# A change to a kernel

A Trainium2 kernel in Tile for eight cores. Each change is traced through the code before it is run; then its result is given, and at the end why.

## The inputs

From the reference program:

~~~python
D_MODEL = 1024
BATCH = 1
SEQ = 1024
DEPTH = 1
D_CONV = D_MODEL
CONV_K = 3
HEAD_DIM = 64
N_HEADS = 16
N_KV_HEADS = 4
GROUP = N_HEADS // N_KV_HEADS
D_ATTN = N_HEADS * HEAD_DIM
D_KV = N_KV_HEADS * HEAD_DIM
WINDOW = 128
BLOCK = 128
ROT_DIM = HEAD_DIM // 4
ROPE_THETA = 500000.0
ATTN_SCALE = 1.0 / math.sqrt(HEAD_DIM)
NEG_INF = -1e30
D_FF = ((8 * D_MODEL // 3 + 255) // 256) * 256
EPS = 1e-5
IN_WIDTHS = (D_CONV, D_CONV, D_CONV, D_ATTN, D_KV, D_KV, D_MODEL, D_MODEL)
N_IN = sum(IN_WIDTHS)
SPLIT_POINTS = tuple(int(v) for v in np.cumsum(IN_WIDTHS)[:-1])
kernel_name = "hybrid_gated_conv_swa_sink_block"
_drawn_inputs = setup_float32
def setup_float32(seed: int = 0) -> dict:
    key = jax.random.key(0)
    ks = jax.random.split(key, 13)
    f32 = jnp.float32
    def w(k, shape, fan_in):
        return jax.random.normal(k, shape, f32) * (fan_in ** -0.5)
    def gain(k, shape):
        return 1.0 + 0.05 * jax.random.normal(k, shape, f32)
    return {
        "x": jax.random.normal(ks[0], (BATCH, SEQ, D_MODEL), f32),
        "g_mix": gain(ks[1], (DEPTH, D_MODEL)),
        "w_in": w(ks[2], (DEPTH, D_MODEL, N_IN), D_MODEL),
        "conv_w": w(ks[3], (DEPTH, CONV_K, D_CONV), CONV_K),
        "attn_sinks": 0.5 * jax.random.normal(ks[4], (DEPTH, N_HEADS), f32),
        "w_conv_out": w(ks[5], (DEPTH, D_CONV, D_MODEL), D_CONV),
        "w_attn_out": w(ks[6], (DEPTH, D_ATTN, D_MODEL), D_ATTN),
        "w_o": w(ks[7], (DEPTH, D_MODEL, D_MODEL), D_MODEL),
        "g_ffn": gain(ks[8], (DEPTH, D_MODEL)),
        "w_gate_up": w(ks[9], (DEPTH, D_MODEL, 2 * D_FF), D_MODEL),
        "w_down": w(ks[10], (DEPTH, D_FF, D_MODEL), D_FF),
        "g_final": gain(ks[11], (D_MODEL,)),
    }
def setup_float32(seed=0):
    import zlib
    import numpy as np
    out = dict(_drawn_inputs(seed))
    spreads = {}
    factors = {'attn_sinks': 8.0}
    for name, (base, spread) in spreads.items():
        noise = np.random.default_rng([zlib.crc32(name.encode()), seed]).standard_normal(out[name].shape)
        drawn = base * np.exp(spread * noise) if base else spread * noise
        out[name] = __import__('jax').numpy.asarray(drawn.astype(out[name].dtype))
    for name, factor in factors.items():
        out[name] = (out[name] * factor).astype(out[name].dtype)
    return out
def setup_inputs():
    return {k: jnp.asarray(v).astype(jnp.bfloat16) for k, v in setup_float32(0).items()}
~~~

## The kernel

This version passes the check below. Parts that the changes do not touch are left out, as marked.

~~~python
import math
import numpy as np
import ml_dtypes
from concourse import mybir, bass
from concourse.masks import make_identity
from concourse.libnrt import (
    PhysicalAddress,
    get_dma_mask_from_physical,
    logical_to_physical_core_id,
)
AF = mybir.ActivationFunctionType
ALU = mybir.AluOpType
BF = mybir.dt.bfloat16
F32 = mybir.dt.float32
EPS = 1e-5
DFF = 2816
HF = DFF // 2
NT = HF // 128
def input_shard_spec():
    return {
        "x": (None, ("core_a", "core_b"), None),
        "conv_w": (None, None, "hbm"),
        "attn_sinks": (None, "hbm"),
        "w_down": (None, "hbm", None),
    }
# ... lines 26 to 47 left out
def kernel(tc, ins, outs):
# ... lines 49 to 53 left out
    SYNC = mybir.DependencyInfo(mybir.DependencyClass.Sync, mybir.DependencyReason.DATA)
    loads = []
    depth = [4]
    def load(dst, src):
        d = tc.keep_in_program_order(nc.sync.dma_start(out=dst, in_=src))
        n = depth[0]
        if len(loads) >= n:
            tc.add_manual_dep(d.ins, loads[-n].ins.name, SYNC, reason="queue depth")
        loads.append(d)
        return d
    import contextlib
    with contextlib.ExitStack() as st:
# ... lines 66 to 68 left out
        psp = st.enter_context(tc.tile_pool(name="ps", bufs=8, space=bass.MemoryType.PSUM))
        def ps(dtype=F32):
            n = 512 if dtype == F32 else 1024
            return psp.tile([128, n], dtype, name="pst", tag="ps")
        def sb(shape, dtype=BF, name=None):
            return pool.tile(shape, dtype, name=name)
        def w8(shape):
            return w8p.tile(shape, BF, name="w8", tag="w8")
        X = ins["x"][0]
        xAB = sb([128, 2, 1024], name="xAB")
        xA, xB = xAB[:, 0], xAB[:, 1]
        vec = sb([8, 128], name="vec")
        nc.sync.dma_start(out=xA, in_=X[0:128, :])
        nc.scalar.dma_start(out=vec[:], in_=ins["g_mix"][0].rearrange("(a b) -> a b", b=128))
        nc.scalar.dma_start(out=xB, in_=X[128:256, :])
        pid = nc.sync.partition_id()
        h = pid % 2
        kv = sb([128, 3, 512], name="kv")
        uhr = sb([128, 4, 2], name="uhr")
# ... lines 88 to 120 left out
        def fill(n, w=512):
            p = ps()
            for _ in range(n):
                keep(nc.tensor.matmul(p[:, 0:w], lhsT=zz[:, 0:128], rhs=zz[:, 0:w], start=True, stop=True))
# ... lines 125 to 130 left out
        W = ins["w_in"][0].rearrange("(k p) n -> p k n", p=128)
        def seg(name, off, size, pieces):
            t = w8([128, 8, size]) if size == 512 else sb([128, 8, size], name=name)
            w = size // pieces
            def go(i):
                m = 4 if pieces > 1 else 8
                for k0 in range(0, 8, m):
                    load(
                        t[:, k0 : k0 + m, i * w : (i + 1) * w],
                        W[:, k0 : k0 + m, bass.ds(h * size + (off + i * w), w)],
                    )
            return t, go
# ... lines 143 to 150 left out
        def go_q(i, ks_=slice(0, 8)):
            load(
                wq[:, ks_, i * 256 : (i + 1) * 256],
                W[:, ks_, bass.ds(h * 512 + (3072 + i * 256), 256)],
            )
# ... lines 156 to 163 left out
        def go_kv(k0):
            load(wkv[:, k0 : k0 + 4, :], W[:, k0 : k0 + 4, bass.ds(h * 128 + 4096, 384)])
        go_kv(0)
        go_kv(4)
        load(cst1[:], cst1_d[bass.ds(pid * 128, 128), :])
        load(cst0[:], cst0_d[:, :])
        go_cx(0)
# ... lines 171 to 179 left out
        def mid_w(name, m):
            src = ins[name][0].rearrange("(k p) n -> p k n", p=128)
            res = []
            for half in range(2):
                t = w8([128, 4, 1024])
                for k in range(0, 4, m):
                    k0 = half * 4 + k
                    load(t[:, k : k + m, :], src[:, k0 : k0 + m, :])
                res.append(t)
            return lambda k, lo, n: res[k // 4][:, k % 4, lo : lo + n]
# ... lines 190 to 194 left out
        GU = ins["w_gate_up"][0].rearrange("(k p) n -> p k n", p=128)
# ... lines 196 to 235 left out
        def turn(n, xt):
            pp = [ps(BF), ps(BF)]
            pv = [p[:].rearrange("p (a b) -> p a b", b=128) for p in pp]
            rows = slice(n * 128, (n + 1) * 128)
            for k in range(8):
                keep(nc.tensor.transpose(pv[k // 5][:, k % 5, :], xt[:, k * 128 : (k + 1) * 128], ident))
            keep(nc.vector.tensor_tensor(
                hU[:, 0:5, rows], pv[0][:, 0:5], gv[:, 0:5].unsqueeze(2).to_broadcast([128, 5, 128]), op=ALU.mult,
            ))
            for k in range(5, 8):
                keep(nc.scalar.mul(hU[:, k, rows], pv[1][:, k - 5, :], gv[:, k : k + 1]))
        def squares(n, xt):
            j0 = rot.tile([128, 512], BF, name="junk", bufs=1)
            j1 = rot.tile([128, 512], BF, name="junkv", bufs=1)
            keep(nc.scalar.activation(j0[:], xt[:, 0:512], AF.Square, scale=1.0 / 32, accum_out=ms[:, 0, n : n + 1]))
            keep(nc.vector.tensor_tensor_reduce(
                out=j1[:], in0=xt[:, 512:1024], in1=xt[:, 512:1024], scale=1.0 / 1024, scalar=EPS,
                op0=ALU.mult, op1=ALU.add, accum_out=ms[:, 1, n : n + 1],
            ))
# ... lines 255 to 274 left out
        def norm_h(i):
            k = 2 * i
            keep(nc.vector.tensor_tensor(
                hT[:, k : k + 2, :], hU[:, k : k + 2, :], rb[:].unsqueeze(1).to_broadcast([128, 2, 256]),
                op=ALU.mult,
            ))
# ... lines 281 to 283 left out
        def arms():
            for arm in tc.SwitchCoreId([mybir.EngineType.Pool], n=128):
                ph = int(arm) % 128
                yield ph, ph % 2, PhysicalAddress.from_phys(ph), PhysicalAddress.from_phys(ph ^ 1)
        def spread(src, dst, sem):
            for ph, hh, me, peer in arms():
                for b, to in ((1 - hh, peer), (hh, me)):
                    cc.remote_dma(
                        dst[:, 4 * hh : 4 * hh + 4, :].rearrange("p a b -> p (a b)"),
                        src[:, b].rearrange("p a b -> p (a b)"),
                        remote_sem=cc.sems[sem], pid=to.pnc, routing_id=to.rid, dma_engine_mask=0xFFFF,
                    )
            cc.wait_inc(cc.sems[sem], 32, acquire=[dst[:]])
        def to_peer(pairs, sem):
            for ph, hh, me, peer in arms():
                for src, dst in pairs:
                    cc.remote_dma(
                        dst, src, remote_sem=cc.sems[sem], pid=peer.pnc, routing_id=peer.rid,
                        dma_engine_mask=0xFFFF,
                    )
            cc.wait_inc(cc.sems[sem], 16 * len(pairs), acquire=[dst for _, dst in pairs])
        def to_next(src, dst, sem):
            for arm in tc.SwitchCoreId([mybir.EngineType.Pool], n=256):
# ... lines 307 to 314 left out
                cc.remote_dma(
                    dst, src, remote_sem=cc.sems[sem], pid=to.pnc, routing_id=to.rid, dma_engine_mask=mask
                )
            cc.wait_inc(cc.sems[sem], 8, acquire=[dst])
        qr = sb([128, 4, 256], name="qr")
        C = cst1[:, 0:256].rearrange("p (b r) -> p b r", b=2)
        S = cst1[:, 256:512].rearrange("p (b r) -> p b r", b=2)
        def rope_mm(src):
            p2 = ps()
            keep(nc.tensor.matmul(p2[:, 0:256], lhsT=perm, rhs=src, start=True, stop=True))
            return p2
        def rope(dst, src, p2):
            t2 = rot.tile([128, 2, 128], BF, name="ropet")
            keep(nc.vector.tensor_tensor(t2[:], p2[:, 0:256].rearrange("p (b r) -> p b r", b=2), S, op=ALU.mult))
            keep(nc.vector.tensor_tensor(dst, src.rearrange("p (b r) -> p b r", b=2), C, op=ALU.mult))
            keep(nc.vector.tensor_tensor(dst, dst, t2[:], op=ALU.add))
        tq = [sq[:, 2 * j : 2 * j + 2, :] for j in range(4)]
        def rope_t(j, p2):
            keep(nc.vector.tensor_tensor(tq[j], p2[:, 0:256].rearrange("p (b r) -> p b r", b=2), S, op=ALU.mult))
        def rope_c(j):
            dst = qr[:, j, :].rearrange("p (b r) -> p b r", b=2)
            nc.gpsimd.tensor_tensor(dst, qbs[j][:].rearrange("p (b r) -> p b r", b=2), C, op=ALU.mult)
            keep(nc.vector.tensor_tensor(dst, dst, tq[j], op=ALU.add))
        def q_mm(p, j, rows, mid=None, ks_=range(8)):
            for k in ks_:
                if mid and k == 6:
                    mid()
                keep(nc.tensor.matmul(
                    p[:, rows], lhsT=wq[:, k, j * 128 : (j + 1) * 128], rhs=hU[:, k, rows],
                    start=(k == 0), stop=(k == 7),
                ))
        def q_proj(j, p=None):
            if p is None:
                p = ps()
                q_mm(p, j, slice(0, 256))
            qb = sb([128, 256], name=f"qb{j}")
            keep(nc.scalar.copy(qb[:], p[:, 0:256]))
            return qb
        cxs = [sb([128, 256], name=f"cxs{i}") for i in range(2)]
        def conv_cx(t):
            p = ps()
            for k in range(8):
                keep(nc.tensor.matmul(
                    p[:, 0:256], lhsT=wcx[:, k, t * 128 : (t + 1) * 128], rhs=hT[:, k, :],
                    start=(k == 0), stop=(k == 7),
                ))
            keep(nc.scalar.copy(cxs[t % 2][:], p[:, 0:256]))
        qp = [ps(), ps()]
        for rows in (slice(0, 128), slice(128, 256)):
# ... lines 364 to 395 left out
        keep(nc.tensor.matmul(p[:, 0:256], lhsT=swap, rhs=kv[:, 1:3, 0:128], start=True, stop=True))
        keep(nc.scalar.copy(kv[:, 1:3, 128:256], p[:, 0:256].rearrange("p (b r) -> p b r", b=2)))
        to_next(kv[:, 2, 0:256], kv[:, 0, 0:256], 13)
        to_next(kv[:, 2, 256:512], kv[:, 0, 256:512], 14)
# ... lines 400 to 423 left out
        class Head:
            def __init__(self, j):
                self.j = j
                self.tt = [None, None]
                self.mx = rot.tile([128, 4], F32, name="mx", bufs=4)
                self.es = rot.tile([128, 4], F32, name="es", bufs=4)
                self.sm = rot.tile([128, 4], F32, name="sm", bufs=4)
                self.pr = rot.tile([128, 4, 256], BF, name="pr", bufs=4)
# ... lines 432 to 444 left out
            def maxes(self, e, only=None):
                j, mx = self.j, self.mx
                sk = nsink[:, 2 * j + e : 2 * j + e + 1]
                for b in (0, 1) if only is None else (only,):
                    if b == 0:
                        self.tt[e] = rot.tile([128, 2, 256], F32, name="tt", bufs=3)
                    keep(nc.vector.tensor_tensor_reduce(
                        out=self.tt[e][:, b, :], in0=self.pp[e][:, b * 256 : (b + 1) * 256],
                        in1=mask[:, b, :], scale=-1.0, scalar=sk,
                        op0=ALU.add, op1=ALU.min, accum_out=mx[:, 2 * e + b : 2 * e + b + 1],
                    ))
            def sink(self):
                keep(nc.vector.tensor_tensor(
                    self.es[:].rearrange("p (e b) -> p e b", e=2),
                    self.mx[:].rearrange("p (e b) -> p e b", e=2),
                    nsink[:, 2 * self.j : 2 * self.j + 2].unsqueeze(2).to_broadcast([128, 2, 2]),
                    op=ALU.subtract,
                ))
            def exps(self, e):
                for b in range(2):
                    i = 2 * e + b
                    keep(nc.scalar.activation(
                        self.pr[:, i, :], self.tt[e][:, b, :], AF.Exp, bias=self.mx[:, i : i + 1], scale=-1.0,
                        accum_out=self.sm[:, i : i + 1],
                    ))
                if e == 1:
                    keep(nc.scalar.activation(self.es[:], self.es[:], AF.Exp))
            def total(self):
                keep(nc.vector.tensor_tensor(self.sm[:], self.sm[:], self.es[:], op=ALU.add))
            def inv(self):
                keep(nc.vector.reciprocal(self.sm[:], self.sm[:]))
            def norm(self):
                pr, sm = self.pr, self.sm
                for i in (0, 2):
                    keep(nc.vector.tensor_scalar(pr[:, i, :], pr[:, i, :], sm[:, i : i + 1], None, op0=ALU.mult))
                keep(nc.scalar.mul(pr[:, 1, :], pr[:, 1, :], sm[:, 1:2]))
                nc.gpsimd.tensor_tensor(pr[:, 3, :], pr[:, 3, :], sm[:, 3:4].to_broadcast([128, 256]), op=ALU.mult)
            def turn(self):
                self.tp = p = ps(BF)
                for i in range(4):
                    for kb_ in range(2):
                        n = 2 * i + kb_
                        keep(nc.tensor.transpose(
                            p[:, n * 128 : (n + 1) * 128], self.pr[:, i, kb_ * 128 : (kb_ + 1) * 128], ident
                        ))
            def turned(self):
                self.pT = pT = rot.tile([128, 8, 128], BF, name="pT")
                keep(nc.vector.tensor_copy(pT[:].rearrange("p a b -> p (a b)"), self.tp[:]))
            def values(self):
                j = self.j
                self.o = o = ps()
                for b in range(2):
                    for kb_ in range(2):
                        keep(nc.tensor.matmul(
                            o[:, b * 256 : (b + 1) * 256],
                            lhsT=kv[:, b + kb_, 256 + 128 * (j // 2) : 384 + 128 * (j // 2)],
                            rhs=self.pT[:, 2 * b + kb_ : 2 * b + kb_ + 5 : 4, :],
                            start=(kb_ == 0), stop=(kb_ == 1),
                        ))
            def done(self):
                ov = self.o[:].rearrange("p (b e r) -> p b e r", b=2, e=2)
                for e in range(2):
                    r = slice(64 * e, 64 * e + 64)
                    keep(nc.scalar.copy(att[r, :, self.j, :], ov[r, :, e, :]))
        us = [sb([128, 258], name=f"u{i}") for i in range(2)]
        for i in range(2):
# ... lines 511 to 513 left out
        class Conv:
            def __init__(self, t):
                self.t = t
            def mm(self, w, t0=None):
                t = self.t
                p = ps()
                for k in range(8):
                    keep(nc.tensor.matmul(
                        p[:, 0:256], lhsT=w[:, k, t * 128 : (t + 1) * 128], rhs=hT[:, k, :],
                        start=(k == 0), stop=(k == 7),
                    ))
                return p
            def cx(self):
                self.pcx = self.mm(wcx)
            def cxs(self):
                keep(nc.scalar.copy(cxs[self.t % 2][:], self.pcx[:, 0:256]))
            def cc(self):
                self.pcc = self.mm(wcc)
            def cb(self):
                self.pcb = self.mm(wcb)
            def u(self):
                t = self.t
                u = us[t % 2]
                keep(nc.vector.tensor_tensor(u[:, 2:258], self.pcc[:, 0:256], cxs[t % 2][:], op=ALU.mult))
                nc.gpsimd.tensor_copy(uhs[:, t, :], u[:, 256:258])
            def tap(self, i):
# ... lines 540 to 542 left out
                if i == 0:
                    self.y = y = rot.tile([128, 256], BF, name="y")
# ... lines 545 to 553 left out
            def done(self):
                t = self.t
                keep(nc.vector.tensor_scalar(cbh[:, t, :], self.pcb[:, 0:2], 0.5, None, op0=ALU.mult))
                keep(nc.vector.scalar_tensor_tensor(
                    cy[:, :, t, :], in0=self.pcb[:, 0:256].rearrange("p (b r) -> p b r", b=2), scalar=0.5,
                    in1=self.y[:].rearrange("p (b r) -> p b r", b=2), op0=ALU.mult, op1=ALU.mult,
                ))
        def conv_halo():
            d = sb([128, 4, 2], F32, name="uhd")
            e = sb([128, 4], F32, name="uhe")
            keep(nc.vector.tensor_tensor(d[:], uhr[:], cvw[:, 0:4].unsqueeze(2).to_broadcast([128, 4, 2]), op=ALU.mult))
            keep(nc.vector.tensor_tensor(e[:], uhr[:, :, 1], cvw[:, 4:8], op=ALU.mult))
            keep(nc.vector.tensor_tensor(d[:, :, 0], d[:, :, 0], e[:], op=ALU.add))
            keep(nc.vector.scalar_tensor_tensor(d[:], in0=d[:], scalar=flag[:], in1=cbh[:], op0=ALU.mult, op1=ALU.mult))
            keep(nc.vector.tensor_tensor(cy[:, 0, :, 0:2], cy[:, 0, :, 0:2], d[:], op=ALU.add))
        def gates(w, t, p=None, es=range(2)):
            if p is None:
                p = ps()
            for e in es:
                for k in range(8):
                    keep(nc.tensor.matmul(
                        p[:, e * 256 : (e + 1) * 256], lhsT=w[:, k, (t + e) * 128 : (t + e + 1) * 128],
                        rhs=hT[:, k, :], start=(k == 0), stop=(k == 7),
                    ))
            return p
        def tanh(p, dst, t):
            keep(nc.scalar.activation(
                dst[:, :, t : t + 2, :], p[:].rearrange("p (t b r) -> p b t r", t=2, b=2), AF.Tanh, scale=0.5
            ))
        H = [Head(j) for j in range(4)]
        V = [Conv(t) for t in range(4)]
# ... lines 585 to 720 left out
        for b in range(2):
            m2 = rot.tile([128, 512], BF, name="m2")
# ... lines 723 to 729 left out
        for half in range(2):
            for b in range(2):
                for oo in range(4):
                    o = b * 4 + oo
                    reg = px[b][:, oo * 128 : (oo + 1) * 128]
                    for kk in range(4):
                        nc.tensor.matmul(
                            reg, lhsT=Wo(half * 4 + kk, o * 128, 128), rhs=mg[half][:, kk, :],
                            start=False, stop=(half == 1 and oo == 3 and kk == 3),
                        )
        for b in range(2):
# ... lines 741 to 752 left out
        for b in range(2):
            nc.scalar.copy(
                x2T[:, b * 4 : b * 4 + 4, 0:128], px[b][:].rearrange("p (a r) -> p a r", a=4),
            )
        rc = sb([128, 1], F32, name="rc")
        dgo = sb([128, 128], F32, name="dgo")
        def stats():
            p = ps()
            for k in range(8):
                nc.tensor.matmul(p[:, 0:1], lhsT=sq[:, k, :], rhs=ones[:, 0:1], start=(k == 0), stop=(k == 7))
            nc.vector.tensor_scalar(rc[:], p[:, 0:1], EPS, None, op0=ALU.add)
            nc.gpsimd.tensor_tensor(rc[:], rc[:], nhalf[:, 0:1], op=ALU.pow)
            nc.vector.tensor_scalar(dgo[:], ident, rc[:], None, op0=ALU.mult)
        def stats2():
            p = ps()
            nc.tensor.matmul(p[:, 0:128], lhsT=onesf[:], rhs=dgo[:], start=True, stop=True)
            nc.vector.tensor_copy(rsB[:, 0:4:3, :], p[:, 0:128].rearrange("p (s r) -> p s r", s=2))
            to_peer([(rsB[:, 0], rsB[:, 1]), (rsB[:, 3], rsB[:, 2])], 5)
        aT = [sb([128, NT, 128], name=f"aT{P}") for P in range(2)]
        def gu(i, dst, rhs):
            for e, w in enumerate((Wg, Wu)):
                for k in range(8):
                    nc.tensor.matmul(dst(e), lhsT=w(k, i), rhs=rhs(k), start=(k == 0), stop=(k == 7))
        def ffn_act(t, s_in, dsts):
            sl = rot.tile([128, 256], BF, name="ffs", bufs=3)
            sv = sl[:].rearrange("p (a r) -> p a r", a=2)
            nc.scalar.activation(sv, t(0), AF.Silu)
            for n, d in enumerate(dsts):
                nc.vector.tensor_tensor(d, sv[:, n, :], t(1)[:, n, :], op=ALU.mult)
        def wide(i):
            p = ps()
            v = p[:].rearrange("p (e s r) -> p e s r", e=2, s=4)
            gu(i, lambda e: v[:, e, 0:4:3, :], lambda k: xs[:, 0:4:3, k, :])
            return v
        def wide2(i, v, then):
            gu(i, lambda e: v[:, e, 1:3, :], lambda k: xs[:, 1:3, k, :])
            if then:
                then()
            t = rot.tile([128, 2, 2, 128], BF, name="fft", bufs=3)
            nc.vector.tensor_tensor(
                t[:].rearrange("p e a r -> p e (a r)"), v.rearrange("p e s r -> p e (s r)"),
                rsB[:].rearrange("p s r -> p (s r)").unsqueeze(1).to_broadcast([128, 2, 256]), op=ALU.mult,
            )
            ffn_act(lambda e: t[:, e], 2, [aT[0][:, i, :], aT[1][:, i, :]])
        def narrow(P, i, mids=(None, None)):
            p = ps()
            v = p[:].rearrange("p (a e r) -> p a e r", a=2, e=2)
            for n in range(2):
                gu(
                    i + n, lambda e: v[:, n, e, :].rearrange("p (s r) -> p s r", s=2),
                    lambda k: xs[:, 2 * P : 2 * P + 2, k, :],
                )
            if mids[0]:
                mids[0]()
            pin = keep if mids[0] else (lambda x: x)
            t = rot.tile([128, 2, 2, 128], BF, name="fft", bufs=3)
            pin(nc.vector.tensor_tensor(
                t[:].rearrange("p a e r -> p (a e) r"), p[:].rearrange("p (a r) -> p a r", a=4),
                rsB[:, 2 * P : 2 * P + 2, :].rearrange("p s r -> p (s r)").unsqueeze(1).to_broadcast([128, 4, 128]),
                op=ALU.mult,
            ))
            sl = rot.tile([128, 2, 128], BF, name="ffs", bufs=3)
            pin(nc.scalar.activation(sl[:], t[:, :, 0, :], AF.Silu))
            if mids[1]:
                mids[1]()
            pin(nc.vector.tensor_tensor(aT[P][:, i : i + 2, :], sl[:], t[:, :, 1, :], op=ALU.mult))
        AHEAD = 5
        pf = []
        for i in range(AHEAD - 1):
            pf.append(wide(i))
            if i == 1:
                stats()
        x2r = sb([128, 1024], name="x2r")
        p = ps(BF)
        for k in range(8):
            nc.tensor.transpose(p[:, k * 128 : (k + 1) * 128], x2T[:, k, 0:128], ident)
        nc.vector.tensor_copy(x2r[:], p[:])
        for i in range(AHEAD):
            if i == 2:
                pf.append(wide(AHEAD - 1))
            wide2(i, pf[i], stats2 if i == 0 else None)
        dgf = hT[:, :, 0:128]
        nc.gpsimd.tensor_tensor(
            dgf, ident.unsqueeze(1).to_broadcast([128, 8, 128]),
            cvw[:, 20:28].unsqueeze(2).to_broadcast([128, 8, 128]), op=ALU.mult,
        )
        epsb = sb([128, 1], F32, name="epsb")
        nc.gpsimd.memset(epsb[:], EPS)
        pz = xA
        yb = xB
        own = (slice(0, 64), slice(64, 128))
        CH = (((0, 512), (512, 512)),)
        zt = w8p.tile([128, 1024], BF, name="zt", tag="w8")
        wt = w8p.tile([128, 1024], BF, name="wt", tag="w8")
        def down(P):
            po = [ps() for _ in CH[P]]
            def mm(i, c):
                lo, n = CH[P][c]
                j, off = divmod(lo, 512)
                nc.tensor.matmul(
                    po[c][:, 0:n], lhsT=aT[P][:, i, :], rhs=Wd(i, j)[:, off : off + n],
                    start=(i == 0), stop=(i == NT - 1),
                )
            def copy_z(c):
                lo, n = CH[P][c]
                r = own[1 - P]
                if c == 0:
                    nc.vector.tensor_copy(pz[r, lo : lo + n], po[c][r, 0:n])
                else:
                    nc.scalar.copy(pz[r, lo : lo + n], po[c][r, 0:n])
            def send_z(lo, n, sem):
                to_peer([(pz[own[1 - P], lo : lo + n], rz[own[P], lo : lo + n])], sem)
            for i in range(NT):
                for c in range(len(po)):
                    mm(i, c)
            for c in range(len(po)):
                copy_z(c)
            send_z(0, 1024, 6)
            return po
        def store(P, cs, ks_, after=None):
            with tc.If(pid == 0):
                store_(P, cs, ks_, after)
        def store_(P, cs, ks_, after=None):
            d = nc.sync.dma_start(
                out=out[0].rearrange("(k s p) n -> s p k n", s=2, p=64)[P][:, ks_, cs],
                in_=outF[own[P], ks_, cs],
            )
            if after is not None:
                tc.add_manual_dep(d.ins, after.ins.name, SYNC, reason="let the sums go first")
        def final(P, po):
            r = own[P]
            sst = sb([128, 4], F32, name=f"sst{P}")
            rsf = sb([128, 1], F32, name=f"rsf{P}")
            def gain(lo, n):
                cs = slice(lo, lo + n)
                keep(nc.vector.tensor_tensor(wt[r, cs], zt[r, cs], gfin[r, cs], op=ALU.mult))
            def own_sum(c):
                lo, n = CH[P][c]
                cs = slice(lo, lo + n)
                keep(nc.vector.tensor_tensor(zt[r, cs], po[c][r, 0:n], x2r[r, cs], op=ALU.add))
            def add(c):
                lo, n = CH[P][c]
                cs = slice(lo, lo + n)
                keep(nc.vector.tensor_tensor(zt[r, cs], zt[r, cs], rz[r, cs], op=ALU.add))
            def square_v(c):
                lo, n = CH[P][c]
                cs = slice(lo, lo + n)
                junk = rot.tile([128, 512], BF, name="junkv", bufs=1)
                keep(nc.vector.tensor_tensor_reduce(
                    out=junk[r, 0:n], in0=zt[r, cs], in1=zt[r, cs], scale=1.0 / 1024,
                    scalar=EPS, op0=ALU.mult, op1=ALU.add, accum_out=sst[r, c : c + 1],
                ))
            def square(c):
                lo, n = CH[P][c]
                cs = slice(lo, lo + n)
                junk = rot.tile([128, 512], BF, name="junk", bufs=1)
                keep(nc.scalar.activation(
                    junk[r, 0:n], zt[r, cs], AF.Square, scale=1.0 / 32, accum_out=sst[r, c : c + 1]
                ))
            def scaled(lo, n):
                cs = slice(lo, lo + n)
                keep(nc.vector.tensor_scalar(yb[r, cs], wt[r, cs], rsf[r], None, op0=ALU.mult))
            def close0():
                keep(nc.vector.tensor_tensor(rsf[r], sst[r, 0:1], sst[r, 1:2], op=ALU.add))
                nc.gpsimd.tensor_tensor(rsf[r], rsf[r], nhalf[r, 0:1], op=ALU.pow)
            return own_sum, add, square, square_v, gain, close0, scaled
        ALL = tuple(range(8))
        def send_y(src, rows, pieces, groups, also=None):
            for arm in tc.SwitchCoreId([mybir.EngineType.Pool], n=256):
                lg = arm.logical
                k = lg % 8
                phys = [
                    logical_to_physical_core_id(lg - k + s, arm.node_id_4, trn_type="TRN2") for s in range(8)
                ]
                masks = [get_dma_mask_from_physical(p, phys[0]) for p in phys]
                to = PhysicalAddress.from_phys(phys[0])
                for runs, sem in pieces:
                    if any(k in ranks for ranks in runs):
                        for g in range(groups):
                            w = 1024 // groups
                            cc.remote_dma(
                                outF[rows, k, g * w : (g + 1) * w], src(g), remote_sem=cc.sems[sem],
                                pid=to.pnc, routing_id=to.rid, dma_engine_mask=masks[k],
                            )
                if also:
                    src2, dst2, sem2 = also
                    peer = PhysicalAddress.from_phys(arm.pa.phys ^ 1)
                    cc.remote_dma(
                        dst2, src2, remote_sem=cc.sems[sem2], pid=peer.pnc, routing_id=peer.rid,
                        dma_engine_mask=0xFFFF,
                    )
                if k == 0:
                    for runs, sem in pieces:
                        tot = sum(bin(masks[s]).count("1") for ranks in runs for s in ranks) * groups
                        cc.wait_inc(
                            cc.sems[sem], tot, acquire=[outF[rows, ranks[0] : ranks[-1] + 1, :] for ranks in runs]
                        )
            if also:
                cc.wait_inc(cc.sems[also[2]], 16, acquire=[also[1]])
        out_v = out[0].rearrange("(k s p) n -> s p k n", s=2, p=64)[1]
        pzT, zT = [mg[b][:].rearrange("p a r -> p (a r)") for b in range(2)]
        rzT = attF[:, 0:4, :].rearrange("p a r -> p (a r)")
        class Last:
            def __init__(self, s, r0, n, groups, cuts):
                self.s, self.r0, self.n, self.groups = s, r0, n, groups
                self.v = {}
                for fs in cuts:
                    nf = fs.stop - fs.start
                    v = ps()[:, 0 : 2 * n * nf].rearrange("p (f e r) -> p f e r", f=nf, e=2)
                    self.v[fs.start, fs.stop] = v
                    for f in range(nf):
                        self.v[fs.start + f] = v[:, f]
                at = slice(8 * r0, 8 * (r0 + n))
                self.pz, self.rz, self.z = [t[:, at].rearrange("p (f r) -> p f r", f=8) for t in (pzT, rzT, zT)]
                self.q = sq[:, :, 64 * s : 64 * s + n]
                self.p = slice(0, n if groups == 1 else 32 * groups)
                self.y = (xA, xB)[s][self.p, 0 : 1024 // groups]
                self.sd = sb([128, 1], F32, name=f"sd{s}")
            def mm1(self, i, f, start, stop):
                keep(nc.tensor.matmul(
                    self.v[f], lhsT=Wd(i, f // 4)[:, (f % 4) * 128 : (f % 4 + 1) * 128],
                    rhs=aT[1][:, i, :].rearrange("p (e r) -> p e r", e=2)[:, :, self.r0 : self.r0 + self.n],
                    start=start, stop=stop,
                ))
            def mm(self, f):
                for i in range(NT):
                    self.mm1(i, f, i == 0, i == NT - 1)
            def mm_all(self):
                for i in range(NT):
                    for f in range(8):
                        self.mm1(i, f, i == 0 and f == 0, i == NT - 1 and f == 7)
            def copy(self, fs):
                return keep(nc.scalar.copy(self.pz[:, fs], self.v[fs.start, fs.stop][:, :, 0]))
            def pair(self, fs):
                return [t[:, fs].rearrange("p f r -> p (f r)") for t in (self.pz, self.rz)]
            def send(self, fs, sem):
                to_peer([self.pair(fs)], sem)
            def own_sum(self, fs):
                keep(nc.vector.tensor_tensor(
                    self.z[:, fs], self.v[fs.start, fs.stop][:, :, 1], x2T[:, fs, 64 + self.r0 : 64 + self.r0 + self.n], op=ALU.add
                ))
            def add(self, fs):
                keep(nc.vector.tensor_tensor(self.z[:, fs], self.z[:, fs], self.rz[:, fs], op=ALU.add))
            def square(self, fs):
                keep(nc.scalar.activation(self.q[:, fs], self.z[:, fs], AF.Square, scale=1.0 / 32))
            def square_v(self, fs):
                keep(nc.vector.scalar_tensor_tensor(
                    self.q[:, fs], in0=self.z[:, fs], scalar=1.0 / 1024, in1=self.z[:, fs],
                    op0=ALU.mult, op1=ALU.mult,
                ))
            def banks(self):
                self.st = ps()
                self.pt = [ps(), ps()]
            def sums(self, fs):
                for f in range(fs.start, fs.stop):
                    for g in range(self.groups):
                        keep(nc.tensor.matmul(
                            self.st[32 * g : 32 * g + self.n, 0:1], lhsT=self.q[:, f], rhs=ones[:, 0:1],
                            start=(f == 0), stop=(f == 7),
                        ))
            def turn(self, fs):
                for f in range(fs.start, fs.stop):
                    if self.groups == 1:
                        g, (b, h) = 0, divmod(f, 4)
                    else:
                        m = 4 // self.groups
                        g, b, h = f // (2 * m), f // m % 2, f % m
                    keep(nc.tensor.matmul(
                        self.pt[b][32 * g : 32 * g + self.n, h * 128 : (h + 1) * 128], lhsT=self.z[:, f],
                        rhs=dgf[:, f], start=True, stop=True,
                    ))
            def inv(self):
                r = self.p
                keep(nc.scalar.activation(self.sd[r], self.st[r, 0:1], AF.Sqrt, bias=epsb[r]))
                keep(nc.vector.reciprocal(self.sd[r], self.sd[r]))
            def scale(self):
                r = self.p
                w = 512 // self.groups
                a, b = [p[r, 0:w] for p in self.pt]
                keep(nc.vector.tensor_scalar(self.y[:, 0:w], a, self.sd[r], None, op0=ALU.mult))
                keep(nc.scalar.mul(self.y[:, w : 2 * w], b, self.sd[r]))
            def send_out(self, pieces, also=None):
                send_y(lambda g: self.y[32 * g : 32 * g + self.n], self.rows(), pieces, self.groups, also)
            def store_own(self):
                if self.groups == 1:
                    nc.scalar.dma_start(out=out[0][self.rows(), :], in_=self.y)
                elif self.n == 32:
                    nc.scalar.dma_start(
                        out=out[0][self.rows(), :].rearrange("r (g c) -> g r c", g=self.groups), in_=self.y
                    )
                else:
                    w = 1024 // self.groups
                    for g in range(self.groups):
                        nc.scalar.dma_start(
                            out=out[0][self.rows(), g * w : (g + 1) * w], in_=self.y[32 * g : 32 * g + self.n]
                        )
            def rows(self):
                return slice(64 + self.r0, 64 + self.r0 + self.n)
            def store(self, eng, ranks):
                ks_ = slice(ranks[0], ranks[-1] + 1)
                eng.dma_start(out=out_v[self.r0 : self.r0 + self.n, ks_, :], in_=outF[self.rows(), ks_, :])
        def last():
            f8, f6, f2 = slice(0, 8), slice(0, 6), slice(6, 8)
            A, B = Last(0, 0, 32, 1, (f8,)), Last(1, 32, 32, 2, (f6, f2))
            A.mm_all()
            sent = A.copy(f8)
            A.send(f8, 7)
            A.own_sum(f8)
            store(0, slice(0, 1024), slice(0, 3), sent)
            for f in range(6):
                B.mm(f)
            A.add(f8)
            A.square(f8)
            A.banks()
            A.sums(f8)
            A.turn(f8)
            part = B.copy(f6)
            B.send(f6, 8)
            B.own_sum(f6)
            store(0, slice(0, 1024), slice(3, 5), part)
            for f in (6, 7):
                B.mm(f)
            A.inv()
            A.scale()
            done = B.copy(f2)
            A.send_out(((((1,), (4, 5)), 11), (((2, 3), (6, 7)), 19)), (*B.pair(f2), 9))
            with tc.If(pid_g == 0):
                A.store(nc.gpsimd, (1,))
                A.store(nc.gpsimd, (4, 5))
            store(0, slice(0, 1024), slice(5, 8), done)
            B.add(f6)
            B.square(f6)
            A.store_own()
            B.own_sum(f2)
            B.banks()
            B.sums(f6)
            B.turn(f6)
            B.add(f2)
            B.square_v(f2)
            B.sums(f2)
            B.turn(f2)
            B.inv()
            B.scale()
            B.send_out(((((1,),), 12), (((4, 5),), 16), (((2, 3),), 17), (((6, 7),), 18)))
            B.store_own()
            with tc.If(pid_g == 0):
                B.store(nc.gpsimd, (1,))
                B.store(nc.gpsimd, (4, 5))
            with tc.If(pid == 0):
                A.store(nc.sync, (2, 3))
                A.store(nc.sync, (6, 7))
                B.store(nc.sync, (2, 3))
                B.store(nc.sync, (6, 7))
        for i in range(AHEAD, NT, 2):
            narrow(0, i)
        po0 = down(0)
        own_sum, add, square, square_v, gain, close0, scaled = final(0, po0)
        def sums():
            own_sum(0)
            own_sum(1)
            add(0)
            square(0)
            add(1)
            square_v(1)
            close0()
        def gains():
            gain(0, 512)
            gain(512, 512)
        def scales():
            scaled(0, 512)
            scaled(512, 512)
            send_y(lambda g: yb[own[0]], own[0], (((ALL,), 10),), 1)
        narrow(1, 5, (sums, gains))
        narrow(1, 7, (scales, None))
        narrow(1, NT - 2)
        keep(nc.scalar.activation(za[:], rc[:], AF.Sqrt))
        last()
~~~

## The check

Each version is built for the chip and then run in the instruction-level simulator with its race detector on. The run must end, and the outputs must be finite and agree with the reference within bounds. A version can fail by a data race, a semaphore race, a deadlock, NaN or inf, wrong values, a read of memory that it has not written, or a refusal by the build. The simulator fills memory that was never written with NaN and refuses most reads of bytes that still belong to an earlier tile. Tile gives a tile its slot at its first write; tiles of one tag take their slots in the order in which the code first writes them, while other ready work may be reordered; a deadlock over slots is found when the kernel is built.

## Change 1, to the kernel above

~~~diff
--- before.py
+++ after.py
@@ -1053,7 +1053,7 @@
                 eng.dma_start(out=out_v[self.r0 : self.r0 + self.n, ks_, :], in_=outF[self.rows(), ks_, :])
         def last():
             f8, f6, f2 = slice(0, 8), slice(0, 6), slice(6, 8)
-            A, B = Last(0, 0, 32, 1, (f8,)), Last(1, 32, 32, 2, (f6, f2))
+            A, B = Last(0, 0, 32, 1, (f8,)), Last(1, 32, 32, 4, (f6, f2))
             A.mm_all()
             sent = A.copy(f8)
             A.send(f8, 7)
@@ -1079,6 +1079,9 @@
             with tc.If(pid_g == 0):
                 A.store(nc.gpsimd, (1,))
                 A.store(nc.gpsimd, (4, 5))
+            with tc.If(pid == 0):
+                A.store(nc.sync, (2, 3))
+                A.store(nc.sync, (6, 7))
             store(0, slice(0, 1024), slice(5, 8), done)
             B.add(f6)
             B.square(f6)
@@ -1094,13 +1097,11 @@
             B.inv()
             B.scale()
             B.send_out(((((1,),), 12), (((4, 5),), 16), (((2, 3),), 17), (((6, 7),), 18)))
-            B.store_own()
             with tc.If(pid_g == 0):
                 B.store(nc.gpsimd, (1,))
                 B.store(nc.gpsimd, (4, 5))
+            B.store_own()
             with tc.If(pid == 0):
-                A.store(nc.sync, (2, 3))
-                A.store(nc.sync, (6, 7))
                 B.store(nc.sync, (2, 3))
                 B.store(nc.sync, (6, 7))
         for i in range(AHEAD, NT, 2):
~~~

### Trace

1. Hunks in order.
- `Last(1, 32, 32, 4, (f6, f2))`: B's `groups` goes from 2 to 4. It touches `self.p`, `self.y` (in `xB`), the output partitions in `st` and `pt`, `scale`, `send_y` counts on sems 12, 16, 17, 18, and `store_own`.
- The `If(pid == 0)` block with `A.store(nc.sync, (2, 3))` and `(6, 7)` moves up, ahead of `store(0, ..., slice(5, 8), done)`. It touches `outF`, `out` and the sync queue.
- `B.store_own()` moves behind the Pool stores of B; it touches `xB`, `out` and the scalar queue.

2. Shapes for B. `self.p = slice(0, 32 * 4)` is 0:128, and `self.y = xB[0:128, 0:256]`. `xB` is [128, 1024], so this is in bounds. `sd` is [128, 1] and `epsb` is memset on all 128 partitions. `cuts` is unchanged: 2·32·6 = 384 and 2·32·2 = 128 fp32, each within one bank. No tile is added or enlarged.

3. `turn` by hand: `m = 4 // 4` = 1, `g = f // 2`, `b = f % 2`, `h = f % 1` = 0.
- f=0: `pt[0][0:32, 0:128]`; f=1: `pt[1][0:32, 0:128]`.
- f=3: `pt[1][32:64, 0:128]`.
- f=6: `pt[0][96:128, 0:128]`; f=7: `pt[1][96:128, 0:128]`.

Each (bank, quadrant) is written exactly once, with `start=True, stop=True`. All 128 rows of columns 0:128 in both banks are filled before `scale`.

4. Is an output at partition 96 legal? The Trainium skill's tensor page lists start partitions 0/32/64/96 and makes the output's start the column tile. M is 32, so the write fits quadrant 3. The operands span K=128 rows, so the four writers are column tiles of one row span, not different row tiles.

5. Do the four interleaved groups in `st` clear each other? For f=0 the matmuls go to `st[0:32]`, `[32:64]`, `[64:96]`, `[96:128]`, column 0, each with `start=True`; f=1 to 7 accumulate, with f=7 closing. The PSUM page of the Trainium skill gives the cleared region as bank × quadrants written, so g=1's start leaves g=0's bits alone. `B.sums(f6)` then `B.sums(f2)` continues the same groups; `B.turn(f6)` between them writes other tiles. Every row receives the same 32 row sums, as the replicated layout needs.

6. `inv` reads `st[0:128, 0:1]`, fully written by step 5. `scale`: w = 512 // 4 = 128; `a = pt[0][0:128, 0:128]` goes to `y[:, 0:128]`, `b = pt[1]...` to `y[:, 128:256]`. Group g therefore holds feature blocks 2g and 2g+1, that is output columns 256g to 256g+255. The scalar of row 32g+r is row r's own factor. Vector and ScalarE each read a PSUM tile and write bf16 to SBUF, which is legal.

7. `send_y` with groups=4: w = 256, source `y[32g : 32g+32]` is [32, 256], destination `outF[96:128, k, 256g : 256g+256]`, the same shape. For g=3 the columns are 768:1024. Each sender issues 4 writes per piece, and the wait is `count("1") * groups`, which scales to 4 as well. With 16-bit masks two ranks give at most 2·16·4 = 128. Each of 12, 16, 17, 18 has one wait in B; the numbers differ from A's 11, 19, 9.

8. Are rows 64:128 of `xB` still in use when `B.scale` writes them? `yb = xB` is used with `own[0]`, rows 0:64, and `send_y(lambda g: yb[own[0]], ...)` reads those. Rows 64:128 are residual input from the start of the kernel. Both are accesses to the tile `xAB`, whose reads before the write Tile orders; no printed line reads x from there after `B.scale`. A's `y` lies in `xA`, a different column range.

9. `store_own` for B takes `self.n == 32`: destination `r (g c) -> g r c` with g=4 is [4, 32, 256], source [128, 256]. Partition 32g+r walks as (g, r), so element order agrees. The SBUF side keeps partitions in dim 0, heeding the DMA page's warning. Slowest dims 4 and 128 give k=4; the count still reaches 16 by the Trainium skill's rule.

10. Can the earlier sync stores block for ever? On rank 0 they wait for `cc.wait_inc(cc.sems[19], ...)`, which Pool reaches inside `A.send_out`, before that point in program order. Remote ranks send A's rows from their own Pool streams, with nothing from rank 0's sync queue required. The later sync work, `store(0, ..., 5:8)` and B's stores, has no consumer in the printed code, so a delay is only a delay. The slots are unaffected.

11. The moved `B.store_own` reads `xB` after `B.scale` as before; it writes `out` rows 96:128, while the Pool stores write ranks 1, 4, 5, rows from 128 on. A's moved stores write s=1, p 0:32 of ranks 2, 3, 6, 7; `store(0, ...)` writes s=0. No bytes overlap, and all ranks 1 to 7 remain covered.

12. Nothing found stands against the change. The riskiest access is the new output at `st`/`pt` `[96:128]` with interleaved starts, closed by `32 * g : 32 * g + self.n` keeping each group in its own quadrant. What remains open is unseen builder handling of smaller remote writes. The forecast is a pass.

Verdict before the run: it passes the check (chance of passing: 88 in 100).

### Result

The version passed the check.

## Why change 1 passed

A near version read memory that it had not written, or went out of bounds:

~~~text
concourse.bass_interp.WorkerFailure: Worker process crashed during simulation: 7 (exit code 1), 8 (exit code 1)
Worker 7 raised RuntimeError: Attempt to read data for psum tensor pst_5380 (id: 82) accessed memory that's potentially conflicting with
- pst_4308 (line 72, id: 74)
(The other workers' errors are in this exception's `raised`, and on stderr.)
~~~

From that version to this one:

~~~diff
--- before.py
+++ after.py
@@ -981,5 +981,5 @@
                 for i in range(NT):
                     for f in range(8):
-                        self.mm1(i, f, i == 0 and f in (0, 6), i == NT - 1 and f in (5, 7))
+                        self.mm1(i, f, i == 0 and f == 0, i == NT - 1 and f == 7)
             def copy(self, fs):
                 return keep(nc.scalar.copy(self.pz[:, fs], self.v[fs.start, fs.stop][:, :, 0]))
@@ -1054,11 +1054,9 @@
         def last():
             f8, f6, f2 = slice(0, 8), slice(0, 6), slice(6, 8)
-            A, B = Last(0, 0, 40, 1, (f6, f2)), Last(1, 40, 24, 2, (f6, f2))
+            A, B = Last(0, 0, 32, 1, (f8,)), Last(1, 32, 32, 4, (f6, f2))
             A.mm_all()
-            A.copy(f6)
-            sent = A.copy(f2)
+            sent = A.copy(f8)
             A.send(f8, 7)
-            A.own_sum(f6)
-            A.own_sum(f2)
+            A.own_sum(f8)
             store(0, slice(0, 1024), slice(0, 3), sent)
             for f in range(6):
@@ -1082,4 +1080,7 @@
                 A.store(nc.gpsimd, (1,))
                 A.store(nc.gpsimd, (4, 5))
+            with tc.If(pid == 0):
+                A.store(nc.sync, (2, 3))
+                A.store(nc.sync, (6, 7))
             store(0, slice(0, 1024), slice(5, 8), done)
             B.add(f6)
@@ -1097,11 +1098,9 @@
             B.scale()
             B.send_out(((((1,),), 12), (((4, 5),), 16), (((2, 3),), 17), (((6, 7),), 18)))
-            B.store_own()
             with tc.If(pid_g == 0):
                 B.store(nc.gpsimd, (1,))
                 B.store(nc.gpsimd, (4, 5))
+            B.store_own()
             with tc.If(pid == 0):
-                A.store(nc.sync, (2, 3))
-                A.store(nc.sync, (6, 7))
                 B.store(nc.sync, (2, 3))
                 B.store(nc.sync, (6, 7))
~~~

The easiest place to break is B's replicated tail. `inv` and `scale` read whole ranges: `self.p = slice(0, n if groups == 1 else 32 * groups)` is 0:128. `sums` and `turn` write only `32 * g : 32 * g + self.n` per group. With `Last(1, 32, 32, 4, (f6, f2))`, n is 32, so four writers fill 0:32, 32:64, 64:96 and 96:128, in column 0 of `st` and columns 0:128 of both `pt` tiles. No row is left over.

The near version shows what n = 32 prevents. Its `Last(1, 40, 24, 2, (f6, f2))` reads 0:64 but writes 0:24 and 32:56, so 24:32 and 56:64 still carry an earlier tile's data. The message fits this: a read of `pst_5380` met bytes of `pst_4308`. It names neither the reading line nor the rows, but in the printed tail only B's `inv` and `scale` read such rows, and the `AF.Sqrt` activation in `inv`, which reads `st`, comes first. A in that version has groups 1, so its range stops at n = 40.

The deciding rule is the checker's refusal of bytes that belong to an earlier tile, applied to ranges fixed by the code. The four accumulations in one bank stay apart because, by the PSUM page, `start` clears bits only in the bank × quadrants written, and each group has its own quadrant.

On a chip. No chip run of this version is shown, and a pass in the simulator leaves that open.

The trace in hindsight. The forecast was right. Steps 3, 5 and 6 decided it: they counted the rows that `turn` and `sums` write against the 0:128 that `inv` and `scale` read. They did not say that this coverage depends on n = 32.

Step 10 is false in "they wait for `cc.wait_inc(cc.sems[19], ...)`, which Pool reaches": by default that call executes nothing on Pool. It declares a count, and rank 0's later accesses to the `outF` slices in `acquire=` wait for it. The conclusion that the moved stores cannot block for ever still stands.

Step 5's "Every row receives the same 32 row sums" holds for each group of 32 rows; a single row receives one sum.

The result settles, for the build and the simulator, step 12's doubt about smaller remote writes.

To carry over. When a change alters the group count or rows per group of a replicated PSUM layout, compare the rows each group writes with the range read afterwards: here a stride of 32 leaves gaps unless n is 32.
